# A change to a kernel

A Trainium2 kernel in raw Bass. Each change is traced through the code before it is run; then its result is given, and at the end why.

## The inputs

From the reference program:

~~~python
D_MODEL = 1024
BATCH = 1
SEQ = 512
DEPTH = 2
A_HEADS = 16
A_KV_HEADS = 4
A_HEAD_DIM = 64
A_REP = A_HEADS // A_KV_HEADS
IDX_HEADS = 8
IDX_DIM = 64
IDX_TOPK_MAX = 256
Q_BLOCK = 128
A_Q = A_HEADS * A_HEAD_DIM
A_KV = A_KV_HEADS * A_HEAD_DIM
A_IN = A_Q + 2 * A_KV + IDX_HEADS * IDX_DIM + IDX_DIM + IDX_HEADS
A_SPLITS = (A_Q, A_Q + A_KV, A_Q + 2 * A_KV, A_Q + 2 * A_KV + IDX_HEADS * IDX_DIM,
            A_Q + 2 * A_KV + IDX_HEADS * IDX_DIM + IDX_DIM)
B_HEADS = 4
B_DK = D_MODEL // 2 // B_HEADS
B_DV = D_MODEL // B_HEADS
B_GATE_RANK = 16
B_GATE_TAU = 16.0
B_CHUNK = 64
B_QK = B_HEADS * B_DK
B_V = B_HEADS * B_DV
B_IN = 2 * B_QK + 2 * B_V + B_GATE_RANK
B_SPLITS = (B_QK, 2 * B_QK, 2 * B_QK + B_V, 2 * B_QK + 2 * B_V)
D_FF = 4 * D_MODEL
ROPE_THETA = 500000.0
ROT_DIM = A_HEAD_DIM // 4
LN_EPS = 1e-5
RMS_EPS = 1e-6
DN_ALPHA = (2 * DEPTH) ** 0.25
DN_BETA = (8 * DEPTH) ** -0.25
N_A_LAYERS = (DEPTH + 1) // 2
N_B_LAYERS = DEPTH // 2
DEPTH_2 = 1
def setup_inputs(seed=0):
    out = dict(first_inputs(seed))
    for name, value in second_inputs(seed + 1).items():
        if name != "x":
            out[name + "_2"] = value
    return out
def setup_inputs(seed=0):
    import zlib
    import numpy as np
    out = dict(_drawn_inputs(seed))
    spreads = {}
    factors = {'b_b_a': 5.668,
     'b_g_norm': 8.0,
     'norm_mix_g_2': 8.0,
     'q_norm_g_2': 8.0,
     'k_norm_g_2': 8.0,
     'conv_b_2': 200.0,
     'mlstm_norm_g_2': 31.79,
     'norm_ffn_g_2': 11.503,
     'final_norm_g_2': 22.954}
    for name, (base, spread) in spreads.items():
        noise = np.random.default_rng([zlib.crc32(name.encode()), seed]).standard_normal(out[name].shape)
        drawn = base * np.exp(spread * noise) if base else spread * noise
        out[name] = jnp.asarray(drawn.astype(out[name].dtype))
    for name, factor in factors.items():
        out[name] = (out[name] * factor).astype(out[name].dtype)
    return out
~~~

## The kernel

This version passes the check below. Parts that the changes do not touch are left out, as marked.

~~~python
from contextlib import ExitStack
import numpy as np
import concourse.bass as bass
from concourse import mybir
F = mybir.dt.float32
R = mybir.dt.float32r
I32 = mybir.dt.int32
U8 = mybir.dt.uint8
ALU = mybir.AluOpType
ACT = mybir.ActivationFunctionType
AX = mybir.AxisListType.X
P = 128
T = 4
SEQ = 512
D = 1024
ALPHA = 4.0 ** 0.25
BIG = 1e30
NRAW = 3
NHL = 2
CH = 2048
# ... lines 21 to 23 left out
C_ID, C_CB, C_CBT, C_ONE, C_INV, C_RC, C_RS = 0, 128, 256, 384, 512, 520, 776
# ... lines 25 to 48 left out
        self.sem, self.n, self.value = sem, 0, {}
    def up(self, *names):
        self.n += 1
        for name in names:
            self.value[name] = self.n
        return self.sem, 1
    def at(self, name):
        return self.sem, self.value.get(name, 0)
    def now(self):
        return self.sem, self.n
# ... lines 59 to 63 left out
    def wait_ge(self, sem, value):
        if value > self.seen.get(sem.name, 0):
            self.seen[sem.name] = value
            self.engine.wait_ge(sem, value)
class Count:
    def wait_ge(self, sem, value):
        return self
    def then_inc(self, sem, by):
        return self
# ... lines 73 to 77 left out
class Banks:
    def __init__(self):
        self.of, self.read = {}, {}
        self.restart()
    def restart(self):
        self.order, self.user, self.before = list(range(8)), [None] * 8, {}
    def take(self, name, hold=False):
        b = self.order.pop(0)
        if not hold:
            self.order.append(b)
        self.before[name], self.user[b], self.of[name] = self.user[b], name, b
        return b
    def drop(self, name):
        self.order.append(self.of[name])
    def free(self, name, sem):
        return self.read.get(self.before[name], (sem, 0))
# ... lines 94 to 104 left out
    def take(self, prepare, look=1):
        i = self.used
        while i in self.ada_of:
            i += 1
        self.used = i + 1
        self.reach(prepare, look)
        return i
    def reach(self, prepare, look):
        ahead = self.used - 1
        for _ in range(look):
# ... lines 115 to 126 left out
    for _ in range(n):
        yield
def tick(jobs, n=1):
    for _ in range(n):
# ... lines 131 to 142 left out
def weight_plan(a_w_in, a_w_o, b_w_in, b_w_o, mlp_w_up, mlp_w_down, w_ada_2, w_in_2, w_out_2, w_gate_2, w_up_2, w_down_2):
    chunks, slot_of, ada_of, mixed = [], {}, {}, []
    turn = []
# ... lines 146 to 226 left out
def program(nc, x, positions, a_w_in, a_w_o, b_w_in, b_w_a2, b_b_a, b_g_norm, b_w_o, ln_mix_g, ln_mix_b,
# ... lines 228 to 231 left out
    with ctx:
        def sb(name, shape, dt=F):
            return ctx.enter_context(nc.sbuf_tensor(name, shape, dt))
        def sem(name):
            return ctx.enter_context(nc.semaphore(name))
# ... lines 237 to 239 left out
        raw = sb("raw", [P, NRAW, CH])
        wh = sb("wh", [P, NHL, CH], R)
        wl = sb("wl", [P, NHL, CH], R)
        with nc.sbuf_tensor("rz", [P, T, 1024], F) as rz:
# ... lines 244 to 248 left out
        C = sb("C", [P, C_END])
# ... lines 250 to 259 left out
        rot = sb("rot", [P, 2, T, 16])
# ... lines 261 to 272 left out
        with nc.sbuf_tensor("A", [P, 13344], F) as A:
# ... lines 274 to 279 left out
        bank = [ctx.enter_context(nc.psum_tensor(f"bank{i}", [P, 512], F)) for i in range(8)]
        s_gemm = Signal(sem("s_gemm"))
        s_turn = Signal(sem("s_turn"))
        s_mm = Signal(sem("s_mm"))
        s_high = Signal(sem("s_high"))
        s_xhigh = Signal(sem("s_xhigh"))
        s_act = Signal(sem("s_act"))
        s_low = Signal(sem("s_low"))
# ... lines 288 to 290 left out
        s_step = Signal(sem("s_step"))
        s_plow = Signal(sem("s_plow"))
        s_pool = Signal(sem("s_pool"))
# ... lines 294 to 299 stand in the diff
        G_WA2, G_M2, G_QK, G_FIN = 5, 9, 11, 12
        banks = Banks()
        chunks, slot_of, ada_of, mixed, core2 = weight_plan(a_w_in, a_w_o, b_w_in, b_w_o, mlp_w_up, mlp_w_down, w_ada_2, w_in_2, w_out_2,
                                            w_gate_2, w_up_2, w_down_2)
        slots = [(wh[:, 0], wl[:, 0]), (wh[:, 1], wl[:, 1]), (wh2, wl2), (wh3, wl3), (wal[:, 0], wal[:, 1])]
        last_in, slot_before = {}, {}
        for i, slot in slot_of.items():
# ... lines 307 to 313 stand in the diff
            return s_raw[i % NRAW], 16 * (i // NRAW + 1)
        def col(n, width):
            return small[:, n:n + width]
        ident = C[:, C_ID:C_ID + P]
# ... lines 318 to 353 left out
        qT = A[:, 0:4096].rearrange("p (j s) -> p j s", j=8)
# ... lines 355 to 358 left out
        bias = A[:, 7168:9216].rearrange("p (t n) -> p t n", t=T)
        tmp = A[:, 9216:11264].rearrange("p (t n) -> p t n", t=T)
# ... lines 361 to 367 left out
        PB1 = [rz[:, i // 2, 512 * (i % 2):512 * (i % 2) + 512] for i in range(8)]
        LAG = {"A": 3, "B": 2}
        PT1 = [kd, gb[:, :].rearrange("p (t n) -> p t n", t=T)]
# ... lines 371 to 416 left out
        def tensor_program(pe):
# ... lines 418 to 422 left out
            def parts(i):
                nk, ncol = chunks[i][1:3]
                H, L = (v[:, 0:nk * ncol].rearrange("p (k n) -> p k n", k=nk) for v in slots[slot_of[i]])
                return H, L, nk, ncol
            def turn(key, src, nt, ready):
                for j in range(nt):
                    b = banks.take((key, j))
                    w.wait_ge(*banks.free((key, j), s_act.sem))
                    w.wait_ge(*ready)
                    for t in range(T):
                        step = pe.transpose(bank[b][:, t * P:(t + 1) * P], src[:, t, j * P:(j + 1) * P], ident)
                    step.then_inc(*s_turn.up((key, j)))
            def gemm_tok(key, n, x_key, ticks=0, last_ticks=None, after=None, before=None, x_ready=None):
# ... lines 436 to 438 left out
                while k0 < 8:
# ... lines 440 to 443 left out
                    H, L, nk, ncol = parts(i)
                    assert ncol == n, (ncol, n)
# ... lines 446 to 457 stand in the diff
                            pe.matmul(o, X, L[:, k, :], start=False, stop=False)
                            step = pe.matmul(o, Y, H[:, k, :], start=False, stop=kk == 7)
                        names = [(key, t)] if k0 + nk == 8 else []
# ... lines 461 to 463 left out
                        if k0 + nk == 8:
# ... lines 465 to 468 left out
                    k0 += nk
            def gemm_T(key, x_key, ticks=0, at_end=None):
                i = cur.take(skip)
                H, L, nk, ncol = parts(i)
                assert nk == 8
                n = min(P, ncol)
                w.wait_ge(*low_of(i))
                for j in range(max(1, ncol // P)):
                    o = bank[banks.take((key, j))][0:n, :]
                    w.wait_ge(*banks.free((key, j), s_act.sem))
# ... lines 479 to 491 left out
            def panel_row(key, hi, lo, k0, ready, nk, first, i, t):
                for c in range(2):
                    H, L = parts(i[c])[0:2]
# ... lines 495 to 533 left out
            def turn_alone(key, t, src, ready):
                for q in range(2):
                    name = (key, "alone", t, q)
                    b = banks.take(name)
                    w.wait_ge(*banks.free(name, s_act.sem))
                    w.wait_ge(*ready)
                    for k in range(4 * q, 4 * q + 4):
                        step = pe.transpose(bank[b][:, (k % 4) * P:(k % 4) * P + P], src[:, k * P:(k + 1) * P], ident)
                    step.then_inc(*s_turn.up(name, *([(key, "row", t)] if q else [])))
            def cross(row_key, hi, lo, k0, k_ready, nk, first, x_key, groups, src, ready):
                i = [cur.take(skip, len(groups) + 1), cur.take(skip, 0)]
                def row(t):
                    panel_row(row_key, hi, lo, k0, k_ready, nk, first, i, t)
                def turned(t):
                    turn_row(x_key, t, src(t), ready(t))
                row(0)
                row(1)
                turned(0)
                row(2)
                turned(1)
                row(3)
                taken = [(key, cur.take(skip)) for key in groups]
                for p in range(2):
                    cols = slice(256 * p, 256 * p + 256)
                    for key, i in taken if p == 0 else taken[2:] + taken[:2]:
                        H, L, nk_, ncol = parts(i)
                        n, nj = min(P, ncol), max(1, ncol // P)
                        if p == 0:
                            w.wait_ge(*low_of(i))
                            for j in range(nj):
                                banks.take((key, j), True)
                                w.wait_ge(*banks.free((key, j), s_act.sem))
                        for k in range(8):
                            w.wait_ge(*s_xlow.at((x_key, p, k)))
                            for j in range(nj):
                                o = bank[banks.of[key, j]][0:n, cols]
                                c = slice(j * P, j * P + n)
                                pe.matmul(o, H[:, k, c], xh[:, k, cols], start=k == 0, stop=False)
                                pe.matmul(o, L[:, k, c], xh[:, k, cols], start=False, stop=False)
                                step = pe.matmul(o, H[:, k, c], xl[:, k, cols], start=False, stop=k == 7)
                                if p and k == 7:
                                    step.then_inc(*s_gemm.up((key, j), *([("chunk", i)] if j == nj - 1 else [])))
                            if p == 0 and k == 3 and key in groups[:2]:
                                turned(2 if key == groups[0] else 3)
                        if p:
                            for j in range(nj):
                                banks.drop((key, j))
            def first_half(key, hi, lo, ready, look=1):
# ... lines 582 to 584 left out
                for c in range(2):
                    i = cur.take(skip, look if c else 1)
                    H, L, nk, ncol = parts(i)
# ... lines 588 to 598 left out
            def first_by_pairs(key, x_key, src, ready):
                i = [cur.take(skip), cur.take(skip, 2)]
                for p in range(2):
                    for c in range(2):
                        H, L, nk, ncol = parts(i[c])
# ... lines 604 to 626 left out
            def down(key, n, nf, last=False, look=1):
# ... lines 628 to 630 left out
                else:
                    for c in range(2):
                        i = cur.take(skip, look if c else 1)
                        H, L, nk, ncol = parts(i)
# ... lines 635 to 653 left out
            def attend(key, bufs, PTs, qv, kv_, vv_, nheads, grp, causal, q_ready):
                N = nheads * T // 2
# ... lines 656 to 672 left out
                def turn_p(i):
                    n = width(i // 2 % T)
                    b = banks.take((key, "p", i))
                    w.wait_ge(*banks.free((key, "p", i), s_act.sem))
                    w.wait_ge(*(s_pool if by_pool(key, i) else s_step).at((key, "norm", i)))
                    for kb in range(n // P):
                        step = pe.transpose(bank[b][:, kb * P:(kb + 1) * P], bufs[i % NB][:, kb * P:(kb + 1) * P], ident)
                    step.then_inc(*s_turn.up((key, "p", i)))
                def outs(j, g):
                    if g == 0:
                        banks.take((key, "o", j), True)
                        w.wait_ge(*banks.free((key, "o", j), s_act.sem))
# ... lines 685 to 689 left out
                    for kb in range(last + 1):
                        c = slice(max(kb, 2 * g) * P if causal else 2 * g * P, (2 * g + 2) * P)
                        for p in range(2):
                            step = pe.matmul(o[64 * p:64 * p + 64, c], vv_(kb, (2 * j + p) // grp), PTs[p][:, kb, c],
                                             start=kb == 0, stop=kb == last)
                    step.then_inc(*s_mm.up((key, "o", j, g)))
# ... lines 696 to 715 stand in the diff
            gemm_T("ik", "x")
            b = banks.take("ikT")
            w.wait_ge(*banks.free("ikT", s_act.sem))
            w.wait_ge(*s_act.at(("ik", 0)))
            for t in range(T):
                step = pe.transpose(bank[b][:, t * 72:(t + 1) * 72], ikf[:, t * P:(t + 1) * P], ident[0:72, 0:72])
            step.then_inc(*s_turn.up("ikT"))
            turn("iqT", tmp, 4, s_step.at("rot iq"))
            turn("ikT2", kd1, 1, s_step.at("rot ik"))
            for t in range(1, T):
                n = P * (t + 1)
                for hh in range(8):
                    half = slice(64 * (hh % 2), 64 * (hh % 2) + 64)
                    b = banks.take(("index", t, hh))
                    w.wait_ge(*banks.free(("index", t, hh), s_act.sem))
# ... lines 731 to 734 left out
            def later(key, src, ready):
                yield from idle(3)
                turn(key, src, 4, ready)
            gemm_tok("kv", 512, "x", 3)
            jobs.append(later("kT", kd, s_pool.at("rot k")))
            gemm_tok(("q", 0), 512, "x", 2)
            jobs.append(later(("qT", 0), tmp, s_pool.at("rot q")))
            gemm_tok(("q", 1), 512, "x", 2)
            drain(jobs)
            def a_ready(hd):
# ... lines 745 to 751 stand in the diff
                return lambda t: s_act.at((x_key, "row", t))
            first_half("o1", xh, xl, lambda k: s_xlow.at(("A", "o", k)), 3)
            cross("o1", xh, xl, 4, lambda k: s_xlow.at(("A", "o", k)), 4, False, "x1", [("m1", "up", 0, 0), ("m1", "up", 0, 1)], rows, normed("x1"))
            mlp("m1", "x1", 3)
            cross(("m1", "down", 7), uh[:, 1], ul[:, 1], 0, lambda f: s_xlow.at(("m1", "u", 7)), 4, True, "x2", [("qk", 0), ("qk", 1), "al"], rows, normed("x2"))
            for q in range(4):
                b = banks.take(("zz", q))
                w.wait_ge(*banks.free(("zz", q), s_act.sem))
# ... lines 760 to 764 left out
            def levels():
                for i in range(len(UNITS) + 4):
                    if 0 <= i - 3 < len(UNITS):
# ... lines 768 to 770 left out
                        w.wait_ge(*banks.free(("lv", i - 3), s_act.sem))
# ... lines 772 to 857 left out
            for t in range(T):
# ... lines 859 to 862 left out
                for k in range(8):
                    H, L = parts(i[k // 4])[0:2]
# ... lines 865 to 922 left out
            def gate_products():
                W = [parts(i) for i in Wo]
                for t in range(T):
                    b = banks.take(("og", t), True)
                    w.wait_ge(*banks.free(("og", t), s_act.sem))
                    for k in range(8):
                        H, L = W[k // 4][0:2]
# ... lines 930 to 939 left out
            def memory():
# ... lines 941 to 950 left out
                for m, (hh, d) in enumerate(MEM):
# ... lines 952 to 963 left out
                    for tt in range(2):
# ... lines 965 to 970 left out
                        for t in (2 * tt, 2 * tt + 1):
                            src = list(range(0, t + 1) if d == 0 else range(t, T))
# ... lines 973 to 996 left out
            for t in range(T):
                for j in range(4):
# ... lines 999 to 1002 left out
                    if t == T - 1:
                        step.then_inc(*s_turn.up(("ymT", j)))
# ... lines 1005 to 1019 left out
        def scalar_program(act):
            w = Waits(act)
            cur = Cursor(chunks, ada_of, core2)
            jobs = []
            def high(i):
# ... lines 1025 to 1030 stand in the diff
                if lent.get(i) == "o1":
                    w.wait_ge(*s_mm.at(("A", "o", 7, 1)))
                elif lent.get(i) == "o2":
                    w.wait_ge(*s_turn.at(("y", "row", T - 1)))
                elif lent.get(i) == "o3":
                    w.wait_ge(*s_turn.at(("ymT", 3)))
                act.activation(slots[slot_of[i]][0][:, 0:n], raw[:, i % NRAW, 0:n], ACT.Copy).then_inc(*s_high.up(i))
            def turned_to(key, nt, dst):
                for j in range(nt):
                    w.wait_ge(*s_turn.at((key, j)))
                    act.activation(dst[:, j, :], bank[banks.of[key, j]][:, :], ACT.Copy).then_inc(*s_act.up((key, j)))
                    banks.read[key, j] = s_act.at((key, j))
            def gemm_tok(key, n, evict, ticks=0, last_ticks=None, first=None):
                k0 = 0
                while k0 < 8:
# ... lines 1046 to 1048 left out
                    nk = chunks[cur.take(high)][1]
# ... lines 1050 to 1101 left out
            def cross(x_key, gain, shift, n_groups):
                cur.take(high, n_groups + 1)
                cur.take(high, 0)
                def row(t):
                    w.wait_ge(*s_row.at((x_key, "mrs", t)))
                    act.activation(h[:, t, :], h[:, t, :], ACT.Identity, bias=mrs[:, t:t + 1],
                                   scale=ln_rs[:, t:t + 1]).then_inc(*s_act.up((x_key, "row", t)))
                row(0)
                row(1)
                row(2)
                half(x_key, 0, gain, shift)
                row(3)
                half(x_key, 1, gain, shift)
                for _ in range(n_groups):
                    cur.take(high)
# ... lines 1117 to 1133 left out
            def mlp(key, look):
                def evict(j, ps, n, q):
# ... lines 1136 to 1141 left out
                    if n > 1:
                        w.wait_ge(*s_gemm.at((key, "u read", n - 2)))
                    act.activation(uh[:, n % 2, i, :], rb[:, i, :], ACT.Copy).then_inc(*s_xhigh.up((key, "u", n, i)))
# ... lines 1145 to 1152 left out
                cur.owed.clear()
            def attend(key, bufs, PTs, nheads, causal, emit, pt1_ready):
                N = nheads * T // 2
# ... lines 1156 to 1162 stand in the diff
                            hd = 2 * j + i % 2
                            pb = bufs[i % NB][:, 0:P * (t + 1) if causal else SEQ]
                            w.wait_ge(*s_step.at((key, "max", i)))
                            act.activation(pb, pb, ACT.Exp, bias=nmx[:, hd, t:t + 1], scale=-1.0,
                                           accum_out=sm[:, hd, t:t + 1]).then_inc(*s_act.up((key, "exp", i)))
                    g = u - lag
                    if 0 <= g < N:
                        j, t = g // T, g % T
                        n = P * (t + 1) if causal else SEQ
                        w.wait_ge(*s_turn.at((key, "p", 2 * g)))
                        if j:
                            w.wait_ge(*s_mm.at((key, "o", j - 1, t // 2)))
# ... lines 1175 to 1181 stand in the diff
                        emit(j, bank[banks.of[key, "o", j]][:, :])
                    yield
            for t in range(T):
                for q in range(2):
                    name = ("x", "alone", t, q)
                    w.wait_ge(*s_turn.at(name))
                    act.activation(xh[:, 4 * q:4 * q + 4, t * P:(t + 1) * P], bank[banks.of.get(name, 0)][:, :].rearrange("p (k s) -> p k s", k=4),
                                   ACT.Copy).then_inc(*s_xhigh.up(("x", t, q)))
# ... lines 1190 to 1199 left out
            w.wait_ge(*s_turn.at("ikT"))
            for q in range(2):
                act.activation(kd1[:, :, q * 64:(q + 1) * 64], pi[:, :, 0:64], ACT.Copy).then_inc(*s_act.up())
# ... lines 1203 to 1232 left out
            def emit_a(j, ps):
# ... lines 1234 to 1290 left out
            def chunks_of_gla():
# ... lines 1292 to 1295 left out
                for c in range(4):
                    for f in range(2):
# ... lines 1298 to 1302 left out
                        for q in (2 * f, 2 * f + 1):
                            o = bank[banks.of["go", c, f]][:, (q % 2) * 256:(q % 2) * 256 + 256]
                            dst = gv[:, c, q * 256:(q + 1) * 256]
# ... lines 1306 to 1444 left out
            def memory():
# ... lines 1446 to 1452 left out
                for m, (hh, d) in enumerate(MEM):
                    for s in range(T):
                        yield
                        o0, o1 = ((s + 1) * P, SEQ) if d == 0 else (0, s * P)
# ... lines 1457 to 1515 left out
            for n in range(len(FG) + 1):
                if n < len(FG):
                    for q in range(FG[n][1] // 2):
# ... lines 1519 to 1523 left out
                        def evict_up(j, ps):
# ... lines 1525 to 1529 left out
                            act.activation(uh[:, n % 2, 2 * q + j, :], ub[:, 2 * (nu % 4) + j, :], ACT.Copy).then_inc(*s_xhigh.up(("m3", "u", nu, j)))
# ... lines 1531 to 1545 left out
        def vector_program(dve):
            w = Waits(dve)
            cur = Cursor(chunks, ada_of, core2)
            jobs = []
# ... lines 1550 to 1556 stand in the diff
                    if kt == 0:
                        w.wait_ge(*(s_mm.at(("ada", r - 1)) if r else s_mm.at(("A", "o", 7, 1))))
                        if r == 2:
                            w.wait_ge(*s_turn.at(("y", "row", T - 1)))
                        w.wait_ge(*s_step.at("cond"))
                        step = dve.tensor_scalar(acc, rw, cond[:, 0:1], None, ALU.mult)
                    else:
                        w.wait_ge(*s_low.at(("ada", r, kt - 1)))
                        step = dve.scalar_tensor_tensor(acc, rw, cond[:, kt:kt + 1], acc, ALU.mult, ALU.add)
                    step.then_inc(*s_low.up(i, ("ada", r, kt), ("ada", r)))
# ... lines 1567 to 1572 stand in the diff
                k0 = 0
                while k0 < 8:
                    if k0 and last_ticks is not None:
                        drain(jobs)
                        ticks = last_ticks
                    nk = chunks[cur.take(low)][1]
                    for t in range(T):
                        if k0 + nk == 8 and evict:
                            evict(t)
                        tick(jobs, ticks)
                    k0 += nk
            def gemm_T(key, evict=None, ticks=0, at_end=None):
                ncol = chunks[cur.take(low)][2]
# ... lines 1586 to 1629 left out
            def cross(row_key, x_key, n_groups, evict):
                cur.take(low, n_groups + 1)
                cur.take(low, 0)
                def column(t, c):
                    row_column(row_key, t, c, evict)
                def scale(t):
                    row_scale(x_key, t)
                    w.wait_ge(*s_row.now())
                    dve.scalar_tensor_tensor(mrs[:, t:t + 1], mv[:, t, 0:1], -1.0, ln_rs[:, t:t + 1], ALU.mult,
                                             ALU.mult).then_inc(*s_row.up((x_key, "mrs", t)))
                for t in range(T - 1):
                    column(t, 0)
                    column(t, 1)
                    scale(t)
                for k in range(4):
                    split(x_key, 0, k)
                column(T - 1, 0)
                split(x_key, 0, 4)
                split(x_key, 0, 5)
                column(T - 1, 1)
                split(x_key, 0, 6)
                split(x_key, 0, 7)
                scale(T - 1)
                for k in range(8):
                    split(x_key, 1, k)
                for _ in range(n_groups):
                    cur.take(low)
# ... lines 1657 to 1696 left out
            def residual(h_ready):
                def evict(t, c, ps, name):
                    hv = h[:, t, c * 512:(c + 1) * 512]
                    w.wait_ge(*h_ready(t))
                    dve.scalar_tensor_tensor(hv, hv, ALPHA, ps, ALU.mult, ALU.add).then_inc(*s_row.up(name))
                    banks.read[name] = s_row.at(name)
                return evict
# ... lines 1704 to 1751 left out
            def rotary(name, view, nh):
                ta = gb[:, 0:nh * 16 * T].rearrange("p (t g k) -> p t g k", t=T, k=16)
                tb = gb[:, 512:512 + nh * 16 * T].rearrange("p (t g k) -> p t g k", t=T, k=16)
                cv = cosd.unsqueeze(2).broadcast_to([P, T, nh, 16])
                sv = sind.unsqueeze(2).broadcast_to([P, T, nh, 16])
                dve.tensor_tensor(ta, view[:, :, :, 0:16], cv, ALU.mult).then_inc(*s_step.up())
                dve.tensor_tensor(tb[:, :, :, 0:8], view[:, :, :, 8:16], sv[:, :, :, 0:8], ALU.mult).then_inc(*s_step.up())
                dve.tensor_tensor(tb[:, :, :, 8:16], view[:, :, :, 0:8], sv[:, :, :, 8:16], ALU.mult).then_inc(*s_step.up())
                w.wait_ge(*s_step.now())
                dve.tensor_tensor(view[:, :, :, 0:16], ta, tb, ALU.add).then_inc(*s_step.up(name))
            def attend(key, bufs, PTs, nheads, causal, emit, pt1_ready):
                N = nheads * T // 2
                NB = len(bufs)
# ... lines 1765 to 1771 stand in the diff
                        for i in (2 * u, 2 * u + 1):
                            hd = 2 * j + i % 2
# ... lines 1774 to 1776 left out
                            if i >= NB:
                                w.wait_ge(*s_turn.at((key, "p", i - NB)))
                            if causal:
                                w.wait_ge(*s_step.at(("bias", t)))
                                dve.tensor_tensor_reduce(pb, bank[b][:, 0:n], bias[:, t, 0:n], -0.125, 3e38, ALU.add, ALU.min,
# ... lines 1782 to 1798 left out
                    g = u - lag
                    if 0 <= g < N:
# ... lines 1801 to 1803 left out
                        w.wait_ge(*s_turn.at((key, "p", i)))
# ... lines 1805 to 1808 left out
                                w.wait_ge(*r)
                        dve.tensor_copy(PTs[1][:, 0:n // P, t * P:(t + 1) * P],
# ... lines 1811 to 1817 stand in the diff
                        emit(j, bank[banks.of[key, "o", j]][:, :])
                        banks.read[key, "o", j] = s_xlow.at((key, "o", j))
                    yield
            for t in range(T):
                for q in range(2):
                    name, c = ("x", "alone", t, q), slice(t * P, (t + 1) * P)
                    w.wait_ge(*s_xhigh.at(("x", t, q)))
                    dve.tensor_tensor(xl[:, 4 * q:4 * q + 4, c], bank[banks.of.get(name, 0)][:, :].rearrange("p (k s) -> p k s", k=4),
                                      xh[:, 4 * q:4 * q + 4, c].bitcast(F), ALU.subtract).then_inc(
                                          *s_xlow.up(("x", t, q), *([("x", k) for k in range(4 * q, 4 * q + 4)] if t == T - 1 else [])))
                    banks.read[name] = s_xlow.at(("x", t, q))
                if t in (0, 3):
                    cur.make(low)
# ... lines 1831 to 1854 left out
            dve.tensor_scalar(sind[:, :, 0:8], sind[:, :, 8:16], -1.0, None, ALU.mult).then_inc(*s_step.up("rot"))
# ... lines 1856 to 1869 left out
            for t in range(1, T):
                n = P * (t + 1)
                s_ = bias[:, t, 0:n]
                for hh in range(8):
                    r, w_ = rel[n_rel % 4], iw[:, t, hh:hh + 1]
# ... lines 1875 to 1877 left out
                    else:
                        w.wait_ge(*s_step.now())
                        dve.scalar_tensor_tensor(s_, r[:, 0:n], w_, s_, ALU.mult, ALU.add).then_inc(*s_step.up(("index", n_rel)))
# ... lines 1881 to 1884 left out
            dve.tensor_copy(bias[:, 0, 0:P], CB).then_inc(*s_step.up(("bias", 0)))
            def top_k():
                for t in range(1, T):
                    n = P * (t + 1)
                    s_, w_ = bias[:, t, 0:n], picked[:, 0:n]
                    src = s_
                    w.wait_ge(*s_step.at(("scored", t)))
                    for r in range(16):
                        if r:
                            w.wait_ge(*s_step.at(("replaced", t, r - 1)))
                        dve.max(m8[:, :], src).then_inc(*s_step.up())
                        w.wait_ge(*s_step.now())
                        dve.match_replace(w_, m8[:, :], src, -3e38).then_inc(*s_step.up(("replaced", t, r)))
# ... lines 1898 to 1920 stand in the diff
                w.wait_ge(*s_mm.at(("zz", q)))
                dve.tensor_scalar(zz[:, q, :], bank[banks.of["zz", q]][:, :], BA[:, q:q + 1], None, ALU.add).then_inc(*s_step.up(("zz", q)))
                banks.read["zz", q] = s_step.at(("zz", q))
            cur.take(low)
# ... lines 1925 to 1931 left out
            dve.scalar_tensor_tensor(zz, zz, 0.0, z2, ALU.min, ALU.subtract).then_inc(*s_step.up())
# ... lines 1933 to 1942 left out
            def levels():
                for i in range(len(UNITS) + 4):
                    g = i - 2
                    if 0 <= g < len(UNITS) and UNITS[g][1] < 7:
# ... lines 1947 to 1949 left out
                        w_, q4, k4 = blk(wb[g % 4], s), blk(gq[:, :, cs], s), blk(gk_[:, :, cs], s)
# ... lines 1951 to 2201 left out
            def memory():
# ... lines 2203 to 2217 left out
                for m, (hh, d) in enumerate(MEM):
                    for s in range(T):
                        yield
                        c0 = s * P if d == 0 else 0
                        o0, o1 = ((s + 1) * P, SEQ) if d == 0 else (0, s * P)
# ... lines 2223 to 2384 left out
        def gpsimd_program(pool):
            w = Waits(pool)
            def rotary(name, view, nh):
                ta = gb[:, 0:nh * 16 * T].rearrange("p (t g k) -> p t g k", t=T, k=16)
                tb = gb[:, 512:512 + nh * 16 * T].rearrange("p (t g k) -> p t g k", t=T, k=16)
                cv = cosd.unsqueeze(2).broadcast_to([P, T, nh, 16])
                sv = sind.unsqueeze(2).broadcast_to([P, T, nh, 16])
                pool.tensor_tensor(ta, view[:, :, :, 0:16], cv, ALU.mult).then_inc(*s_pool.up())
                pool.tensor_tensor(tb[:, :, :, 0:8], view[:, :, :, 8:16], sv[:, :, :, 0:8], ALU.mult).then_inc(*s_pool.up())
                pool.tensor_tensor(tb[:, :, :, 8:16], view[:, :, :, 0:8], sv[:, :, :, 8:16], ALU.mult).then_inc(*s_pool.up())
                w.wait_ge(*s_pool.now())
                pool.tensor_tensor(view[:, :, :, 0:16], ta, tb, ALU.add).then_inc(*s_pool.up(name))
            def attend(key, bufs, nheads, causal):
                NB = len(bufs)
                rc = att[:, 2, 0:nheads, :]
                for i in range(nheads * T):
                    if not by_pool(key, i):
                        continue
                    hd, t = 2 * (i // (2 * T)) + i % 2, i // 2 % T
                    pb = bufs[i % NB][:, 0:P * (t + 1) if causal else SEQ]
                    w.wait_ge(*s_step.at((key, "rc", i)))
                    pool.tensor_scalar(pb, pb, rc[:, hd, t:t + 1], None, ALU.mult).then_inc(*s_pool.up((key, "norm", i)))
# ... lines 2407 to 2409 left out
            def low(i):
                n = chunks[i][1] * chunks[i][2]
                H, L = slots[slot_of[i]]
# ... lines 2413 to 2419 stand in the diff
            rotary("rot k", kd.rearrange("p t (g k) -> p t g k", k=64), 8)
            low(6)
            low(7)
            w.wait_ge(*s_act.at((("q", 0), T - 1)))
# ... lines 2424 to 2429 stand in the diff
            w.wait_ge(*s_row.at(("x1", "h", T - 1)))
            load_two(ln_mlp_g[0], ln_mlp_b[0])
            w.wait_ge(*s_gemm.at((("m1", "down", 7), T - 1, 1)))
            pool.dma_start(wa2, b_w_a2[0]).then_inc(s_gb, 16)
            for i, (c, n) in enumerate(UNITS):
# ... lines 2435 to 2437 left out
                cs = slice(c * P, (c + 1) * P)
                bv = bb[:, :, cs].rearrange("p h (n two s) -> p h n two s", two=2, s=s)
                ref = bv[:, :, :, 0, s - 1:s].broadcast_to([P, 4, 64 // s, s])
                w_ = wb[i % 4].rearrange("p h (n two s) -> p h n two s", two=2, s=s)
# ... lines 2442 to 2444 left out
                pool.tensor_tensor(w_[:, :, :, 1, :], bv[:, :, :, 1, :], ref, ALU.subtract).then_inc(*s_pool.up())
                pool.tensor_tensor(w_[:, :, :, 0, :], ref, bv[:, :, :, 0, :], ALU.subtract).then_inc(*s_pool.up(("lv", i)))
# ... lines 2447 to 2455 left out
            attend("B", PB2, 8, False)
            w.wait_ge(*s_step.at(("ym", T - 1)))
            pool.dma_start(fg, final_norm_g_2.partition_broadcast(P)).then_inc(s_gb, 16)
        def sync_program(sp):
            w = Waits(sp)
# ... lines 2461 to 2468 stand in the diff
                    fetch(0)
            fetch(1)
            for dst, src in small_loads:
                sp.dma_start(dst, src).then_inc(s_in, 16)
            fetch(2)
            for i in range(NRAW, core2):
                w.wait_ge(*low_of(i - NRAW))
                fetch(i)
            w.wait_ge(*s_mm.at("middle"))
            for i in range(core2, len(chunks)):
                w.wait_ge(*low_of(i - NRAW))
                fetch(i)
            for t in range(T):
                w.wait_ge(*s_row.at(("out", t)))
                sp.dma_start(out[0, t * P:(t + 1) * P, :], facc[:, t, :]).then_inc(s_out, 16)
            sp.wait_ge(s_out, 16 * T)
# ... lines 2485 to 2492 left out
        def _(e):
            tensor_program(e)
        @block.scalar
        def _(e):
            scalar_program(e)
        @block.vector
        def _(e):
            vector_program(e)
        @block.gpsimd
        def _(e):
            gpsimd_program(e)
        @block.sync
        def _(e):
# ... lines 2506 to 2534 left out
~~~

## The check

Each version is built for the chip and then run in the instruction-level simulator with its race detector on. The run must end, and the outputs must be finite and agree with the reference within bounds. A version can fail by a data race, a semaphore race, a deadlock, NaN or inf, wrong values, a read of memory that it has not written, or a refusal by the build. The simulator fills memory that was never written with NaN and refuses most reads of bytes that still belong to an earlier tile.

## Change 1, to the kernel above

~~~diff
--- before.py
+++ after.py
@@ -294,6 +294,8 @@
         s_raw = [sem(f"s_raw{i}") for i in range(NRAW)]
         s_h = [sem(f"s_h{t}") for t in range(T)]
         s_in = sem("s_in")
+        s_ident = sem("s_ident")
+        s_first = sem("s_first")
         s_gb = sem("s_gb")
         s_out = sem("s_out")
         signals = [s_gemm, s_turn, s_mm, s_high, s_xhigh, s_act, s_low, s_xlow, s_xhalf, s_row, s_step, s_plow, s_pool]
@@ -307,7 +309,7 @@
             slot_before[i] = last_in.get(slot)
             last_in[slot] = i
         lent = {i: key for i0, key in zip(mixed, ("o1", "o2", "o3")) for i in (i0 + 2, i0 + 3)}
-        pool_low = (4, 5, 6, 7, 8)
+        pool_low = (5, 6, 7, 8)
         def low_of(i):
             return (s_plow if i in pool_low else s_low).at(i)
         def landed(i):
@@ -446,12 +448,14 @@
                     for t in range(T):
                         if before and k0 == 0:
                             before(t)
-                        w.wait_ge(*low_of(i))
+                        w.wait_ge(*(low_of(i) if i else s_low.at("first")))
                         o = bank[banks.of[key, t]][:, 0:n]
                         if k0 == 0:
                             w.wait_ge(*banks.free((key, t), s_act.sem))
                         for k in range(nk):
                             kk = k0 + k
+                            if k == nk // 2:
+                                w.wait_ge(*low_of(i))
                             w.wait_ge(*s_xlow.at(x_ready(t, kk) if x_ready else (x_key, kk)))
                             X, Y = xh[:, kk, t * P:(t + 1) * P], xl[:, kk, t * P:(t + 1) * P]
                             pe.matmul(o, X, H[:, k, :], start=kk == 0, stop=False)
@@ -696,20 +700,32 @@
                     if g:
                         banks.drop((key, "o", j))
                 lag = LAG[key]
-                for u in range(N + lag + 2):
+                for u in range(N + lag + 3):
                     if u < N:
                         scores(u)
                     g = u - lag
                     if 0 <= g < N:
                         turn_p(2 * g)
                         turn_p(2 * g + 1)
-                    g = u - lag - 1
+                    g = u - lag - 2
                     if 0 <= g < N and g % 2:
                         outs(g // T, g % T // 2)
                     yield
+            def warm(n):
+                b = banks.take(("warm", n))
+                w.wait_ge(*banks.free(("warm", n), s_act.sem))
+                w.wait_ge(s_ident, 16)
+                for _ in range(n):
+                    step = pe.transpose(bank[b][:, 0:P], ident, ident)
+                step.then_inc(*s_turn.up(("warm", n)))
+                banks.read["warm", n] = s_turn.at(("warm", n))
             def x_turned(t):
+                if t == 0:
+                    warm(14)
                 for u in ((0, 1), (2,), (3,), ())[t]:
-                    turn_alone("x", u, h[:, u], (s_h[u], 16 if u else 32))
+                    turn_alone("x", u, h[:, u], (s_h[u], 16))
+                    if u == 0:
+                        warm(26)
             for i in range(2):
                 cur.make(skip)
             gemm_tok("iq", 512, "x", before=x_turned, x_ready=lambda t, k: ("x", t, k // 4))
@@ -745,7 +761,7 @@
                 return [s_act.at((("qT", hd // 8), 3)), s_act.at(("kT", 3)), s_act.at(("kv", T - 1))]
             for n, _ in enumerate(attend("A", PB1, PT1, qT, kT, lambda kb, g: vt[:, kb, g * 64:g * 64 + 64], 16, 4, True, a_ready)):
                 if n == 3:
-                    turn(("qT", 1), tmp, 4, s_step.at("rot q1"))
+                    turn(("qT", 1), tmp, 4, s_pool.at("rot q1"))
             def rows(t):
                 return h[:, t]
             def normed(x_key):
@@ -1025,6 +1041,12 @@
                 if i in ada_of:
                     return
                 n = chunks[i][1] * chunks[i][2]
+                if i == 0:
+                    w.wait_ge(s_first, 16)
+                    act.activation(wh[:, 0, 0:n // 2], raw[:, 0, 0:n // 2], ACT.Copy).then_inc(*s_high.up("first"))
+                    w.wait_ge(*landed(i))
+                    act.activation(wh[:, 0, n // 2:n], raw[:, 0, n // 2:n], ACT.Copy).then_inc(*s_high.up(i))
+                    return
                 w.wait_ge(*landed(i))
                 if slot_before[i] is not None:
                     w.wait_ge(*s_gemm.at(("chunk", slot_before[i])))
@@ -1156,7 +1178,7 @@
                 NB = len(bufs)
                 nmx, sm = att[:, 0, 0:nheads, :], att[:, 1, 0:nheads, :]
                 lag = LAG[key]
-                for u in range(N + lag + 2):
+                for u in range(N + lag + 3):
                     if u < N:
                         j, t = u // T, u % T
                         for i in (2 * u, 2 * u + 1):
@@ -1175,7 +1197,7 @@
                         copy_to((key, "pt", 2 * g), PTs[0][:, 0:n // P, t * P:(t + 1) * P],
                                 bank[banks.of[key, "p", 2 * g]][:, 0:n].rearrange("p (k q) -> p k q", q=P))
                         banks.read[key, "p", 2 * g] = s_act.at((key, "pt", 2 * g))
-                    g = u - lag - 1
+                    g = u - lag - 2
                     if 0 <= g < N and g % T == T - 1:
                         j = g // T
                         w.wait_ge(*s_mm.at((key, "o", j, 1)))
@@ -1550,7 +1572,10 @@
             def low(i):
                 if i in pool_low:
                     return
-                w.wait_ge(*landed(i))
+                if i == 0:
+                    w.wait_ge(s_first, 16)
+                else:
+                    w.wait_ge(*landed(i))
                 if i in ada_of:
                     r, kt = ada_of[i] // 8, ada_of[i] % 8
                     rw = raw[:, i % NRAW, :]
@@ -1567,6 +1592,14 @@
                     return
                 n = chunks[i][1] * chunks[i][2]
                 H, L = slots[slot_of[i]]
+                if i == 0:
+                    c = slice(0, n // 2)
+                    w.wait_ge(*s_high.at("first"))
+                    dve.tensor_tensor(L[:, c], raw[:, 0, c], H[:, c].bitcast(F), ALU.subtract).then_inc(*s_low.up("first"))
+                    c = slice(n // 2, n)
+                    w.wait_ge(*s_high.at(i))
+                    dve.tensor_tensor(L[:, c], raw[:, 0, c], H[:, c].bitcast(F), ALU.subtract).then_inc(*s_low.up(i))
+                    return
                 w.wait_ge(*s_high.at(i))
                 dve.tensor_tensor(L[:, 0:n], raw[:, i % NRAW, 0:n], H[:, 0:n].bitcast(F), ALU.subtract).then_inc(*s_low.up(i))
             def gemm_tok(key, evict=None, ticks=0, last_ticks=None):
@@ -1765,7 +1798,7 @@
                 w.wait_ge(*s_step.now())
                 nmx, sm, rc = (att[:, q, 0:nheads, :] for q in range(3))
                 lag = LAG[key]
-                for u in range(N + lag + 2):
+                for u in range(N + lag + 3):
                     if u < N:
                         j, t = u // T, u % T
                         n = P * (t + 1) if causal else SEQ
@@ -1811,7 +1844,7 @@
                                         bank[banks.of[key, "p", i]][:, 0:n].rearrange("p (k q) -> p k q", q=P)).then_inc(
                                             *s_step.up((key, "pt", i)))
                         banks.read[key, "p", i] = s_step.at((key, "pt", i))
-                    g = u - lag - 1
+                    g = u - lag - 2
                     if 0 <= g < N and g % T == T - 1:
                         j = g // T
                         w.wait_ge(*s_xhigh.at((key, "o", j)))
@@ -1898,23 +1931,18 @@
                         src = w_
                         yield
                     w.wait_ge(*s_step.at(("replaced", t, 15)))
-                    dve.tensor_tensor(s_, w_, s_, ALU.is_equal).then_inc(*s_step.up())
-                    w.wait_ge(*s_step.now())
-                    dve.tensor_scalar(s_, s_, -BIG, None, ALU.mult).then_inc(*s_step.up(("bias", t)))
+                    dve.tensor_scalar(s_, w_, -1e38, -BIG, ALU.is_gt, ALU.mult).then_inc(*s_step.up(("bias", t)))
             jobs.append(top_k())
             gemm_tok("kv", None, 3)
             gemm_tok(("q", 0), None, 2)
             gemm_tok(("q", 1), None, 2)
-            w.wait_ge(*s_act.at((("q", 1), T - 1)))
-            w.wait_ge(*s_pool.at("rot q"))
-            rotary("rot q1", tmp.rearrange("p t (g k) -> p t g k", k=64), 8)
             drain(jobs)
             def emit_a(j, ps):
                 dve.tensor_tensor(xl[:, j, :], ps, xh[:, j, :].bitcast(F), ALU.subtract).then_inc(*s_xlow.up(("A", "o", j)))
-            for _ in attend("A", PB1, PT1, 16, True, emit_a, ()):
+            for _ in attend("A", PB1, PT1, 16, True, emit_a, [s_pool.at("rot q1")]):
                 pass
             first_half(3)
-            cross("o1", "x1", 2, residual(lambda t: (s_h[t], 16 if t else 32)))
+            cross("o1", "x1", 2, residual(lambda t: (s_h[t], 16)))
             mlp("m1", "x1", 2, 3)
             cross(("m1", "down", 7), "x2", 3, add_down("m1", 7))
             for q in range(4):
@@ -2413,7 +2441,6 @@
                 w.wait_ge(*landed(i))
                 w.wait_ge(*s_high.at(i))
                 pool.tensor_tensor(L[:, 0:n], raw[:, i % NRAW, 0:n], H[:, 0:n].bitcast(F), ALU.subtract).then_inc(*s_plow.up(i))
-            low(4)
             low(5)
             w.wait_ge(*s_act.at(("kv", T - 1)))
             w.wait_ge(*s_step.at("rot ik"))
@@ -2424,6 +2451,9 @@
             w.wait_ge(*s_pool.at("rot k"))
             rotary("rot q", tmp.rearrange("p t (g k) -> p t g k", k=64), 8)
             low(8)
+            w.wait_ge(*s_act.at((("q", 1), T - 1)))
+            w.wait_ge(*s_pool.at("rot q"))
+            rotary("rot q1", tmp.rearrange("p t (g k) -> p t g k", k=64), 8)
             attend("A", PB1, 16, True)
             w.wait_ge(*s_mm.at(("A", "o", 7, 1)))
             load_two(ln_mix_g[0], ln_mix_b[0])
@@ -2461,8 +2491,12 @@
             def fetch(i):
                 src, nk, ncol = chunks[i]
                 dst = raw[:, i % NRAW, 0:nk * ncol].rearrange("p (k n) -> p k n", k=nk)
+                if i == 0:
+                    sp.dma_start(dst[:, 0:nk // 2], src[:, 0:nk // 2]).then_inc(s_first, 16)
+                    sp.dma_start(dst[:, nk // 2:], src[:, nk // 2:]).then_inc(s_raw[0], 16)
+                    return
                 sp.dma_start(dst, src).then_inc(s_raw[i % NRAW], 16)
-            sp.dma_start(ident, cst[:, C_ID:C_ID + P]).then_inc(s_h[0], 16)
+            sp.dma_start(ident, cst[:, C_ID:C_ID + P]).then_inc(s_ident, 16)
             for t in range(T):
                 sp.dma_start(h[:, t, :], x[0, t * P:(t + 1) * P, :]).then_inc(s_h[t], 16)
                 if t == 0:
~~~

### Trace

1. The hunks in order.
 - Semaphores: `s_ident` and `s_first` added.
 - `pool_low` loses 4.
 - PE `gemm_tok`: waits for chunk 0 split at `k == nk // 2`.
 - PE `attend`: `outs` one trip later, range `N + lag + 3`. New `warm`, taking two PSUM banks. `s_h` waits become 16. `rot q1` is read from `s_pool`.
 - ACT: `high(0)` in two halves; `attend` emits one trip later.
 - DVE: `low(0)` in two halves; `attend` emits later; the `top_k` mask is one instruction; `rot q1` goes; `pt1_ready` gets a member; the residual waits 16.
 - Pool: `low(4)` goes, `rot q1` arrives.
 - SP: `fetch(0)` in two DMAs; `ident` signals `s_ident`.

2. Chunk 0, writers. `gemm_tok("iq", 512, ...)` makes ncol 512; the sum over chunks is 8 k-rows and CH is 2048, so nk=4 and n=2048. The first DMA writes k 0..1, raw columns 0..1023, and adds 16 to `s_first`; the second writes 1024..2047 and takes `s_raw[0]` to 16, the value `landed(0)` asks for. Each DMA in flight has its own semaphore, so the partial-count hazard that the Trainium skill describes for two DMAs sharing one semaphore (DMA page) does not arise.

3. Chunk 0, readers. ACT waits `s_first` and writes wh columns 0..1023 (`s_high` "first"), then waits `landed(0)` and writes the rest (`s_high` 0). DVE waits `s_high.at("first")`, writes L's first half, then waits `s_high.at(i)`. Does DVE's second half lack a wait on `landed(0)`? ACT passed that wait before the increment DVE waits on, so it is ordered. PE waits `s_low.at("first")` for k=0,1 and `low_of(0)` at k=2; `H[:, k, :]` for k=0,1 is exactly columns 0..1023. On t=1..3 the waits are already met.

4. Reuse of raw slot 0. SP's `fetch(3)` waits `low_of(0)`, the second of two `s_low` increments on DVE, which the PSUM page calls strict FIFO. Both DVE reads precede it, and both ACT reads precede those. Ordered.

5. Chunk 4 moves to DVE. Its `low` no longer returns early: it waits `landed(4)` and `s_high.at(4)` and increments `s_low` under 4. `low_of(4)` follows through `pool_low`, both on PE and in SP's `fetch(7)`. Is L's previous use done? ACT's `high` waits `s_gemm` of `slot_before` first, and DVE waits on ACT. Could DVE reach it too late? DVE's cursor prepares it no later than its takes for its own GEMM, and PE issues index work before "kv", so DVE's index loop does not need chunk 4. No cycle is seen.

6. `warm`. Are its banks safe? If "iq" holds four banks (the taking line is left out, but eight `alone` takes already have to rotate without touching open accumulations), the takes run: warm14 bank 4, alone(0,0) 5, alone(0,1) 6, warm26 7, alone(1,0) 4, then 5, 6, 7, 4, 5. alone(1,0) finds ("warm", 14) as its predecessor and waits `banks.read["warm", n]`, an `s_turn` value that PE itself reached. alone(2,1) on bank 7 does the same with 26. The names differ, and nothing reads the result. Source and identity are `ident`, covered by `w.wait_ge(s_ident, 16)`; the output is a [128,128] fp32 PSUM slice. Legal.

7. `s_h[0]` now gets only x's 16. Both printed waits for 32 became 16. A left-out wait for 32 would hang, but none is printed. Later transposes use `ident` on PE, which has already waited for it.

8. Attention lag, PT hazard, case A: lag 3, N=32. Output pair (j=0, half 0) is issued at u=6 after turn g=3; half 1 at u=8 after turn g=5. PT columns of j=1: ACT's g=4 copy (u=7) waits `("o", 0, 0)`, issued at u=6; g=5 (u=8) waits the same; g=6 (u=9) waits `("o", 0, 1)`, issued at u=8. All waits point to earlier PE work. DVE's corresponding wait is partly left out, but it concerns the same output names. The last g=31 comes at u=36 and the range ends at 37, so every output is issued. Case B with lag 2 shifts alike.

9. Attention lag, bank cycle. While one o bank is held, seven rotate and each trip takes four. Seven takes before the first score of u lies the second score of u-2; before the second p-bank of u lies the first score of u-1. Their DVE reads come before DVE's emit of trip u. Emit at u=8 waits on ACT, which waits on `outs` at the end of PE's trip 8; PE gets there needing only DVE work of earlier trips or earlier in trip 8. No cycle. The dropped bank's next taker waits on `banks.read[key, "o", j]`.

10. `rot q1` on Pool. It waits for ACT's last q1 eviction and `s_pool.at("rot q")`, so its gb scratch does not overlap the earlier rotary's. PE's transposes of tmp wait `s_pool.at("rot q1")`. `PT1[1]` is a view of gb, which DVE now writes while Pool may still be using it: is that ordered? The new `pt1_ready` member `s_pool.at("rot q1")` is waited on in the loop whose body `w.wait_ge(*r)` is printed, before `dve.tensor_copy(PTs[1]...`. Its guard is left out. The rotary's two-input SBUF work on Pool is legal.

11. Waits lost with DVE's block: `(("q", 1), T - 1)` and `rot q`. DVE's next shared writes follow PE scores, and PE has waited `a_ready`; gb is covered by step 10. Pool's norms come after `rot q1`, which depends on ACT evictions PE issued before attention. PE's hook at n=3 waits on Pool, not the reverse: `rot q1` needs no norm. No deadlock.

12. `top_k`. Before, entries unchanged by the replacement became -1e30; now entries of `w_` above -1e38 do, while picks at -3e38 give 0 × -1e30, a signed zero. Could a masked key sit below -1e38? `bias[0]` is a direct copy of CB and used as an additive bias; CB's contents are left out, and BIG is 1e30. Rows with t≥1 have at least 129 causal keys and 16×8=128 picks, so masked keys need not be picked. The read waits `("replaced", t, 15)`. The next t overwrites `picked` only after `w.wait_ge(*s_step.now())`, which includes the mask instruction. Values agree.

13. Weighing. No fault found in the printed lines. The riskiest new access is DVE's write of gb as `PT1[1]` against Pool's `rot q1`, closed by `[s_pool.at("rot q1")]`; next is the half-chunk read by PE, closed by `if k == nk // 2: w.wait_ge(*low_of(i))`. What remains is left-out lines that use `s_h[0]` or the old `rot q1` name. The forecast is a pass.

Verdict before the run: it passes the check (chance of passing: 85 in 100).

### Result

The version passed the check. It also gave the right result on a Trainium2 chip.

## Why change 1 passed

A near version failed with a semaphore race:

~~~text
SemaphoreRace: PE (I-53) waits for semaphore $116 s_h0 >= 16, which can be met by SP (I-16397) (incremented it to 16) and also by SP (I-16398) (incremented it to 32): on hardware the wait may pass after either.
~~~

From that version to this one:

~~~diff
--- before.py
+++ after.py
@@ -295,4 +295,5 @@
         s_h = [sem(f"s_h{t}") for t in range(T)]
         s_in = sem("s_in")
+        s_ident = sem("s_ident")
         s_first = sem("s_first")
         s_gb = sem("s_gb")
@@ -714,5 +715,5 @@
                 b = banks.take(("warm", n))
                 w.wait_ge(*banks.free(("warm", n), s_act.sem))
-                w.wait_ge(s_h[0], 16)
+                w.wait_ge(s_ident, 16)
                 for _ in range(n):
                     step = pe.transpose(bank[b][:, 0:P], ident, ident)
@@ -723,5 +724,5 @@
                     warm(14)
                 for u in ((0, 1), (2,), (3,), ())[t]:
-                    turn_alone("x", u, h[:, u], (s_h[u], 16 if u else 32))
+                    turn_alone("x", u, h[:, u], (s_h[u], 16))
                     if u == 0:
                         warm(26)
@@ -1942,5 +1943,5 @@
                 pass
             first_half(3)
-            cross("o1", "x1", 2, residual(lambda t: (s_h[t], 16 if t else 32)))
+            cross("o1", "x1", 2, residual(lambda t: (s_h[t], 16)))
             mlp("m1", "x1", 2, 3)
             cross(("m1", "down", 7), "x2", 3, add_down("m1", 7))
@@ -2496,5 +2497,5 @@
                     return
                 sp.dma_start(dst, src).then_inc(s_raw[i % NRAW], 16)
-            sp.dma_start(ident, cst[:, C_ID:C_ID + P]).then_inc(s_h[0], 16)
+            sp.dma_start(ident, cst[:, C_ID:C_ID + P]).then_inc(s_ident, 16)
             for t in range(T):
                 sp.dma_start(h[:, t, :], x[0, t * P:(t + 1) * P, :]).then_inc(s_h[t], 16)
~~~

The easiest place to break is the start of the load queue. The version adds `warm(14)`, which needs only `ident`, ahead of the transposes that need x. In the near version the `ident` DMA and the t=0 load of `h` both raised `s_h[0]`, and `warm` waited `w.wait_ge(s_h[0], 16)`. The message names that shape: a PE wait for `s_h0 >= 16` that one SP increment (to 16) or the other (to 32) can meet. The two SP instructions are likely the `ident` load and the t=0 load of `h`.

The rule comes from the message and from the Trainium skill's DMA page: DMAs can complete out of order and post their increments engine by engine, so one semaphore for two DMAs in flight does not tell which has landed. A total of 32 does; 16 does not.

Here `sp.dma_start(ident, cst[:, C_ID:C_ID + P]).then_inc(s_ident, 16)` gives the constant its own semaphore, `warm` waits `s_ident`, and both printed waits for x fall to `(s_h[u], 16)` and `(s_h[t], 16)`. The split chunk 0 follows the same rule with `s_first` and `s_raw[0]`.

The trace in hindsight. The forecast was right. Steps 6 and 7 cover the place where the near version broke: `warm` waits `s_ident`, and `s_h[0]` receives only x's 16. Step 2 states the shared-semaphore rule, but applies it to chunk 0 only. Steps 5, 6, 8, 10 and 12 rest in part on left-out lines: the cursor, the bank take of "iq", the DVE waits before the PT copy, the guard around `w.wait_ge(*r)`, and CB's contents. The pass settles for the simulator the doubts of steps 7 and 10: no hidden wait for 32 hangs, and no race on gb is reported. The result on the chip was right as well.

To carry over. When a change adds a wait for only the first of two DMAs that share a semaphore, check whether the other DMA's increments can meet it; each needs its own semaphore unless the other's increments are ordered after that wait or after the increments it counts, and with separate semaphores every old total must be lowered to match.
